# A change to a kernel

A Trainium2 kernel in Tile for eight cores. Each change is traced through the code before it is run; then its result is given, and at the end why.

## The inputs

From the reference program:

~~~python
D_MODEL = 1024
BATCH = 1
SEQ = 512
DEPTH = 2
N_MIXERS = 2
N_HGRN_LAYERS = (DEPTH + 1) // 2
N_ATTN_LAYERS = DEPTH // 2
HGRN_EXPAND = 128
HGRN_HEADS = D_MODEL // HGRN_EXPAND
HGRN_HEAD_K = HGRN_EXPAND
HGRN_HEAD_V = D_MODEL // HGRN_HEADS
HGRN_CHUNK = 32
ATTN_HEAD_DIM = 64
ATTN_HEADS = D_MODEL // (2 * ATTN_HEAD_DIM)
ATTN_BLOCK = 128
ROPE_THETA = 10000.0
MOE_GROUPS = 4
MOE_EXPERTS_PER_GROUP = 8
MOE_EXPERTS = MOE_GROUPS * MOE_EXPERTS_PER_GROUP
MOE_TOP_K = 2
MOE_FF = D_MODEL // 2
MOE_BLOCK = 256
DEEPNORM_ALPHA = (2 * DEPTH) ** 0.25
DEEPNORM_BETA = (8 * DEPTH) ** -0.25
NORM_EPS = 1e-5
kernel_name = "hybrid_hgrn2_diffattn_hmoe_deepnorm"
_drawn_inputs = setup_float32
def setup_float32(seed: int = 0) -> dict:
    key = jax.random.key(0)
    ks = jax.random.split(key, 24)
    D, F, E = D_MODEL, MOE_FF, MOE_EXPERTS
    nrm = lambda k, shape, s: jax.random.normal(k, shape, jnp.float32) * s
    hgrn_w_in = nrm(ks[6], (N_HGRN_LAYERS, D, 4 * D), D ** -0.5)
    hgrn_w_in = hgrn_w_in.at[:, :, 2 * D:3 * D].multiply(DEEPNORM_BETA)
    attn_w_in = nrm(ks[10], (N_ATTN_LAYERS, D, 3 * D), D ** -0.5)
    attn_w_in = attn_w_in.at[:, :, 2 * D:].multiply(DEEPNORM_BETA)
    return {
        "x": nrm(ks[0], (BATCH, SEQ, D), 1.0),
        "c": nrm(ks[1], (BATCH, D), 1.0),
        "ada_w": nrm(ks[2], (DEPTH, D, 6 * D), 0.5 * D ** -0.5),
        "ada_b": nrm(ks[3], (DEPTH, 6 * D), 0.02),
        "ln_g": 1.0 + nrm(ks[4], (DEPTH, 2, D), 0.02),
        "ln_b": nrm(ks[5], (DEPTH, 2, D), 0.02),
        "hgrn_w_in": hgrn_w_in,
        "hgrn_w_out": nrm(ks[7], (N_HGRN_LAYERS, D, D), DEEPNORM_BETA * D ** -0.5),
        "hgrn_lb": nrm(ks[8], (N_HGRN_LAYERS, HGRN_HEADS * HGRN_HEAD_K), 0.5),
        "hgrn_norm_w": 1.0 + nrm(ks[9], (N_HGRN_LAYERS, HGRN_HEAD_V), 0.02),
        "attn_w_in": attn_w_in,
        "attn_w_out": nrm(ks[11], (N_ATTN_LAYERS, D, D), DEEPNORM_BETA * D ** -0.5),
        "attn_lambda": nrm(ks[12], (N_ATTN_LAYERS, 4, ATTN_HEAD_DIM), 0.1),
        "attn_subln_w": 1.0 + nrm(ks[13], (N_ATTN_LAYERS, 2 * ATTN_HEAD_DIM), 0.02),
        "router_g_w": nrm(ks[14], (DEPTH, D, MOE_GROUPS), D ** -0.5),
        "router_g_b": nrm(ks[15], (DEPTH, MOE_GROUPS), 0.01),
        "router_e_w": nrm(ks[16], (DEPTH, D, E), D ** -0.5),
        "router_e_b": nrm(ks[17], (DEPTH, E), 0.01),
        "moe_w1": nrm(ks[18], (DEPTH, E, D, F), D ** -0.5),
        "moe_w3": nrm(ks[19], (DEPTH, E, D, F), D ** -0.5),
        "moe_w2": nrm(ks[20], (DEPTH, E, F, D), DEEPNORM_BETA * F ** -0.5),
    }
def setup_float32(seed=0):
    import zlib
    import numpy as np
    out = dict(_drawn_inputs(seed))
    spreads = {}
    factors = {'ada_b': 4.767,
     'hgrn_norm_w': 146.846,
     'attn_lambda': 8.0,
     'attn_subln_w': 110.116,
     'router_g_b': 198.155,
     'router_e_b': 168.593}
    for name, (base, spread) in spreads.items():
        noise = np.random.default_rng([zlib.crc32(name.encode()), seed]).standard_normal(out[name].shape)
        drawn = base * np.exp(spread * noise) if base else spread * noise
        out[name] = __import__('jax').numpy.asarray(drawn.astype(out[name].dtype))
    for name, factor in factors.items():
        out[name] = (out[name] * factor).astype(out[name].dtype)
    return out
def setup_inputs():
    return {k: jnp.asarray(v).astype(jnp.bfloat16) for k, v in setup_float32(0).items()}
~~~

## The kernel

This version passes the check below. Parts that the changes do not touch are left out, as marked.

~~~python
import math
import numpy as np
import ml_dtypes
from concourse import mybir
import concourse.bass as bass
from concourse.dve_ops import TENSOR_MUL_SAT
from concourse.kernels.custom_comms.mesh import tile_mesh_allgather_device, tile_mesh_alltoall_device
AF = mybir.ActivationFunctionType
ALU = mybir.AluOpType
AX = mybir.AxisListType
BF = mybir.dt.bfloat16
F32 = mybir.dt.float32
# ... lines 13 to 21 left out
def input_shard_spec():
    A = ("core_a", "core_b", "hbm")
    F4 = ("core_a", "core_b")
    return {"c": (None, A), "ada_w": (None, A, None),
            "moe_w1": (None, None, None, F4), "moe_w3": (None, None, None, F4),
            "moe_w2": (None, None, F4, None)}
def _consts():
# ... lines 29 to 36 left out
    add("ident", np.eye(128))
# ... lines 38 to 59 left out
def kernel(tc, ins, outs):
# ... lines 61 to 63 left out
    _body(tc, ins, outs, order)
def _body(tc, ins, outs, order):
    nc = tc.nc
    V, S_, T, GP = nc.vector, nc.scalar, nc.tensor, nc.gpsimd
# ... lines 68 to 73 left out
    with tc.sbuf_pool(name="sb", bufs=1) as sb, tc.sbuf_pool(name="ex", bufs=4) as ex:
        pid = nc.partition_id()
# ... lines 76 to 79 left out
        ident = C("ident")
# ... lines 81 to 97 left out
        awin = sb.tile([128, 8, 3, 128], BF, name="awin")
# ... lines 99 to 110 left out
        def bc(v, n=64):
            return v.unsqueeze(2).to_broadcast([128, 8, n])
        ewt = {}
        eslice = bass.ds
        paced, depth = [], [2]
# ... lines 116 to 118 left out
        V.memset(epsT[:], EPS)
        def pdma(out, in_, probe):
            if len(paced) >= depth[0]:
                j = len(paced) % 64
                nc.sync.dma_start(out=junk[:, j:j + 1], in_=paced[-depth[0]])
            nc.sync.dma_start(out=out, in_=in_)
            paced.append(probe)
        def gate(ap):
# ... lines 127 to 142 stand in the diff
            for a in range(0, 4, 2):
                e = bass.ds(h4 + (g * 8 + a), 2)
                pdma(w2[:, a:a + 2, :], ins["moe_w2"][i, e, :, :].rearrange("e f d -> f e d"), w2[0:1, a, 0:1])
        HV = []
        def half(r, dt):
            if dt == 0:
                HV.append((sb.tile([128, 8, 64], BF, name="rbf", tag="rbf"), sb.tile([128, 8, 64], BF, name="sqb", tag="sqb")))
            if dt % 4 == 3:
# ... lines 151 to 154 left out
        def warm(ps, n, tag="warm", bufs=1):
            wp = ps.tile([128, 512], F32, name="warm", tag=tag, bufs=bufs)[:, 0:256]
            for _ in range(n):
                T.matmul(wp, ident, consts[:, 0:256], start=True, stop=True)
        with tc.sbuf_pool(name="hpo", bufs=1) as ho:
# ... lines 160 to 163 left out
            with tc.sbuf_pool(name="ip", bufs=1) as ip:
                c_sb = ip.tile([128, 1], BF, name="c_sb")
                nc.sync.dma_start(out=c_sb[:], in_=ins["c"][0, :].rearrange("(p o) -> p o", o=1))
                nc.scalar.dma_start(out=consts[:, 0:NC0], in_=cdram[:, 0:NC0])
                aw = {}
                def load_aw(i, a):
                    aw[i, a] = ho.tile([128, 2048], BF, name="aw", tag="aw", bufs=3)
                    nc.sync.dma_start(out=aw[i, a][:], in_=ins["ada_w"][i, :, a * 2048:(a + 1) * 2048])
                load_aw(0, 0)
                vecB = ip.tile([96, 128], BF, name="vecB")
                nc.sync.dma_start(out=vecB[:], in_=ins["ada_b"][:, :].rearrange("i (t p) -> (i t) p", p=128))
                x_sb = ex.tile([128, 4, 1024], BF, name="x_sb", tag="w2")
                for q in range(4):
                    nc.sync.dma_start(out=x_sb[:, q, :], in_=ins["x"][0, q * 128:(q + 1) * 128, :])
# ... lines 178 to 185 left out
                V.tensor_tensor(cond[:, 1:2], cf[:], cond[:, 0:1], op=ALU.subtract)
                def modpart(mps, lhs, out):
# ... lines 188 to 192 left out
                    S_.copy(hi[:, :n], p[:, :n, 0])
# ... lines 194 to 199 left out
                warm(ps, 8, "pj", 3)
                modpart(ps, std(0, 0), mA[:])
                tile_mesh_allgather_device(tc, mAall[:], mA[:], "R p f -> S p R f", replica_groups=G)
                for s in (1, 0, 2, 3):
                    if s == 1:
                        gate(mA[0:1, 0:1])
                    nc.sync.dma_start(out=win[:, :, s, :], in_=ins["hgrn_w_in"][0, :, bass.ds(pid * 128 + s * 1024, 128)].rearrange("(k p) f -> p k f", p=128))
                nc.sync.dma_start(out=consts[:, NC0:], in_=cdram[:, NC0:])
                vecA = ip.tile([66, 128], BF, name="vecA")
                nc.sync.dma_start(out=vecA[64:65, :], in_=ins["hgrn_norm_w"][:, :])
                nc.sync.dma_start(out=vecA[65:66, :], in_=ins["attn_subln_w"][:, :])
                nc.sync.dma_start(out=vecA[0:32, :], in_=ins["ln_g"][:, :, :].rearrange("i j (t p) -> (i j t) p", p=128))
                nc.sync.dma_start(out=vecA[32:64, :], in_=ins["ln_b"][:, :, :].rearrange("i j (t p) -> (i j t) p", p=128))
                load_aw(0, 1)
                load_aw(0, 2)
                nc.sync.dma_start(out=slotid[:], in_=sdram[:, :])
                def load_small(i):
                    nc.sync.dma_start(out=vKb[:, i, 0:2, :], in_=ins["ada_b"][i, 3072:5120].rearrange("(c p k) -> p c k", c=2, p=128))
                    nc.sync.dma_start(out=vKb[:, i, 2, :], in_=ins["ln_g"][i, 0, :].rearrange("(p k) -> p k", p=128))
                    nc.sync.dma_start(out=vKb[:, i, 3, :], in_=ins["ln_b"][i, 0, :].rearrange("(p k) -> p k", p=128))
                    nc.sync.dma_start(out=wrb[i][:, :, 0:4], in_=ins["router_g_w"][i, :, :].rearrange("(k p) f -> p k f", p=128))
                    nc.sync.dma_start(out=wrb[i][:, :, 8:40], in_=ins["router_e_w"][i, :, :].rearrange("(k p) f -> p k f", p=128))
# ... lines 222 to 228 stand in the diff
                T.transpose(pv2[:], vecB[:], ident[0:96, 0:96])
                for q in range(4):
                    for dt in range(8):
                        T.transpose(xp[dt // 2][:, dt % 2, q * 128:(q + 1) * 128], x_sb[:, q, dt * 128:(dt + 1) * 128], ident)
                V.tensor_copy(vB[:], pv2[:])
                V.tensor_reduce(mod[:, 0:16], mAall[:].rearrange("p r f -> p f r"), axis=AX.X, op=ALU.add)
                V.tensor_tensor(mod[:, 0:16], mod[:, 0:16], vB[:, 0:16], op=ALU.add)
                V.tensor_scalar(mod[:, 8:16], mod[:, 8:16], 1.0, None, op0=ALU.add)
                for dt in range(8):
                    xv = xp[dt // 2][:, dt % 2, :]
                    if dt in (2, 5, 7):
                        S_.activation(hT[:, dt, :], xv, AF.Identity, bias=mod[:, dt:dt + 1], scale=mod[:, 8 + dt:9 + dt])
# ... lines 241 to 248 left out
                warm(ps, 4, "pj", 3)
# ... lines 250 to 253 left out
                S_.activation(KK[:], zp[:], AF.Sigmoid, scale=-1.0)
                for a in range(4):
                    V.tensor_scalar(xoA[:, 2 * a:2 * a + 2, :], xp[a][:, :, bass.ds(pid * 64, 64)], ALPHA, None, op0=ALU.mult)
                qp = proj(0)
                qb = ho.tile([128, 512], BF, name="qb", tag="qb")
                S_.copy(qb[:], qp[:])
# ... lines 260 to 266 left out
                S_.copy(vb[:], vp[:])
# ... lines 268 to 273 left out
                V.tensor_tensor(ad[:], pd[:], ident.unsqueeze(1).to_broadcast([128, 4, 128]), op=ALU.mult)
                pv = ps.tile([128, 66], BF, name="pv", tag="pv")
                T.transpose(pv[:], vecA[:], ident[0:66, 0:66])
                S_.copy(vA[:], pv[:])
                gp_ = proj(3)
                gs = ho.tile([128, 512], F32, name="gs", tag="gs")
                S_.activation(gs[:], gp_[:], AF.Sigmoid)
                gw = ho.tile([128, 512], F32, name="gw", tag="gw")
                S_.activation(gw[:], gp_[:], AF.Identity, scale=vA[:, 64:65])
# ... lines 283 to 287 left out
                def finish_mod_v(i):
                    if i == 0:
                        V.tensor_reduce(mBs[:, 0:48], mB0all[:].rearrange("p r f -> p f r"), axis=AX.X, op=ALU.add)
                        return
                    V.tensor_reduce(mBs[:, 48:112], mB1l[0][:].rearrange("p r f -> p f r"), axis=AX.X, op=ALU.add)
# ... lines 293 to 318 left out
            def router_prep_p(i):
# ... lines 320 to 323 left out
                GP.tensor_tensor(W[:], wf[:], A[:].unsqueeze(2).to_broadcast([128, 8, 40]), op=ALU.mult)
                Wp.append(W)
                GP.tensor_tensor(wf[:], wf[:], B[:].unsqueeze(2).to_broadcast([128, 8, 40]), op=ALU.mult)
                Ks.append(combine(vK[:, i, 2, :], vK[:, i, 3, :], modK[:, i, 1, :], modK[:, i, 0, :], "k%d" % i))
                wfs[i] = wf
            def router_prep_s(i):
                WS = sb.tile([128, 2, 40], F32, name="WS", tag="WS")
                V.tensor_reduce(WS[:, 0, :], Wp[i][:].rearrange("p k f -> p f k"), axis=AX.X, op=ALU.add)
                V.tensor_reduce(WS[:, 1, :], wfs[i][:].rearrange("p k f -> p f k"), axis=AX.X, op=ALU.add)
# ... lines 333 to 345 left out
            if True:
                wout = {}
                wout[0] = [ex.tile([128, 4, 1024], BF, name="wout0%d" % a, tag=tg) for a, tg in enumerate(("w1", "w3"))]
                for k in range(0, 4, 2):
                    pdma(wout[0][k // 4][:, k % 4:k % 4 + 2, :], ins["hgrn_w_out"][0, k * 128:(k + 2) * 128, :].rearrange("(k p) f -> p k f", p=128), wout[0][k // 4][0:1, k % 4, 0:1])
                for k in range(4, 8, 2):
                    pdma(wout[0][k // 4][:, k % 4:k % 4 + 2, :], ins["hgrn_w_out"][0, k * 128:(k + 2) * 128, :].rearrange("(k p) f -> p k f", p=128), wout[0][k // 4][0:1, k % 4, 0:1])
                nc.sync.dma_start(out=lp[:], in_=ins["attn_lambda"][0:1, :, :].rearrange("o a b -> o (a b)").partition_broadcast(128))
                if True:
# ... lines 355 to 365 left out
                    for li, h in enumerate(LEVELS):
# ... lines 367 to 378 left out
                        for _ in range(3):
                            T.matmul(wfill[:], ident, consts[:, 0:256], start=True, stop=True)
# ... lines 381 to 384 left out
                        fk = FV[:, :, 1].unsqueeze(2)
                        GP.tensor_tensor(K2[:, 0:n3, :], K2[:, 0:n3, :], fk[:, 0:n3, :].to_broadcast([128, n3, h]), op=ALU.mult)
                        V.tensor_tensor(Q2, Q2, FV[:, :, 0].unsqueeze(2).to_broadcast([128, nb, h]), op=ALU.mult)
                        V.tensor_tensor(K2[:, n3:nb, :], K2[:, n3:nb, :], fk[:, n3:nb, :].to_broadcast([128, nb - n3, h]), op=ALU.mult)
# ... lines 389 to 391 left out
                        V.tensor_tensor(al[:], pl[:], C("m%d" % h).unsqueeze(1).to_broadcast([128, 4, 64]), op=ALU.mult)
                        last = (OV, al)
                        if li == 5:
                            hi0 = ho.tile([128, 48], F32, name="hi", tag="hi", bufs=2)
                            S_.copy(hi0[:], mp_[:, :, 0])
                        if li == 6:
                            V.tensor_tensor(mB0[:], hi0[:], mp_[:, :, 1], op=ALU.add)
                            bcast_ag(c0, 0, mB0all[:], mB0[:], "R p f -> S p R f")
# ... lines 400 to 404 left out
                    for _ in range(4):
                        T.matmul(wfill[:], ident, consts[:, 0:256], start=True, stop=True)
                    a1 = ho.tile([128, 2, 128], BF, name="a1", tag="a1")
                    S_.copy(a1[:], p1[:])
# ... lines 409 to 415 left out
                    for _ in range(5):
                        T.matmul(wfill[:], ident, consts[:, 0:256], start=True, stop=True)
                    a2 = ho.tile([128, 2, 256], BF, name="a2", tag="ad")
                    S_.copy(a2[:], p2[:])
# ... lines 420 to 433 left out
                    for _ in range(26):
                        T.matmul(wfill[:], ident, consts[:, 0:256], start=True, stop=True)
                    for hh in range(2):
                        hs = slice(hh * 256, hh * 256 + 256)
                        S_.activation(rs[:, hs], sss[hh][:], AF.Ln, bias=epsT[:], scale=1.0 / 128)
                        S_.activation(rs[:, hs], rs[:, hs], AF.Exp, scale=-0.5)
# ... lines 440 to 442 left out
                r = sb.tile([128, 8, 64], F32, name="r", tag="r")
                def outproj(i, og, wo, xoA, r, nwarm):
                    oall = sb.tile([128, 8, 64], BF, name="oall", tag="oall")
                    with tc.collective(replica_groups=G, shared_outs=[oall[:]], sems=1) as cc:
                        inc = cc.remote_dma_broadcast_einops(oall[:], og[:].rearrange("p (s f) -> p s f", s=8), remote_sem=cc.sems[0], rearrange="R p S f -> S p R f")
                        if i == 0:
                            finish_mod_p(0)
# ... lines 450 to 457 stand in the diff
                        for dt in range(8):
                            yp = ps.tile([128, 512], F32, name="yp", tag="yp", bufs=5)
                            for k in range(8):
                                T.matmul(yp[:, 0:64], wo[k // 4][:, k % 4, dt * 128:(dt + 1) * 128], oall[:, k, :], start=(k == 0), stop=(k == 7))
                            V.scalar_tensor_tensor(r[:, dt, :], yp[:, 0:64], M(i, 2)[:, dt:dt + 1], xoA[:, dt, :], op0=ALU.mult, op1=ALU.add)
                            half(r, dt)
                outproj(0, og, wout[0], xoA, r, 0)
                X1 = [combineA(LNG(i, 0), LNB(i, 0), "x1%d" % i) for i in range(2)]
                X2 = combineA(LNG(0, 1), LNB(0, 1), "x2")
        def ln_rows(ps, r, halves, W=None, also=None):
# ... lines 468 to 474 left out
            for k in range(8):
                T.transpose(tr[k // 4][:, k % 4 * 128:k % 4 * 128 + 128], rbf[:, k, :], ident)
# ... lines 477 to 484 left out
            warm(ps, 9)
# ... lines 486 to 489 left out
            V.scalar_tensor_tensor(va, st[:, 37:38], 1.0 / 1024, m2, op0=ALU.mult, op1=ALU.subtract)
            V.tensor_scalar(va, va, 0.0, EPS, op0=ALU.max, op1=ALU.add)
            S_.activation(rs, va, AF.Ln)
            S_.activation(rs, rs, AF.Exp, scale=-0.5)
            V.scalar_tensor_tensor(nm, mu, -1.0, rs, op0=ALU.mult, op1=ALU.mult)
            return tr, st2, mu, rs, nm
        def norm_rows(tr, mu, rs, nm):
            zr = sb.tile([64, 1024], BF, name="zr", tag="zr")
            S_.activation(zr[:, 0:512], tr[0][:], AF.Identity, bias=nm, scale=rs)
            V.tensor_scalar(zr[:, 512:1024], tr[1][:], mu, rs, op0=ALU.subtract, op1=ALU.mult)
            return zr
        def moe(i, r, nwarm):
            rout = sb.tile([128, 8, 64], F32, name="rout", tag="r2")
            with tc.sbuf_pool(name="mp", bufs=1) as mp:
                zall = mp.tile([128, 4, 1024], BF, name="zall", tag="xw", bufs=3)
                wt = sb.tile([64, 16], BF, name="wt", tag="wt")
                wallA = mp.tile([128, 4, 8], BF, name="wallA")
                wallB = mp.tile([128, 4, 8], BF, name="wallB")
                xs = mp.tile([128, 8, 1024], BF, name="xs")
                zk = mp.tile([128, 4, 128], BF, name="zk", tag="t", bufs=2)
                xk = mp.tile([128, 512], BF, name="xk", tag="s", bufs=2)
                kab = mp.tile([128, 2], F32, name="kab")
                zp = mp.tile([64, 8, 128], BF, name="zp", tag="act", bufs=2)
                with tc.collective(replica_groups=G, shared_outs=[wallA[:], zall[:], wallB[:], zk[:], xs[:, :, 0:512]], sems=5) as cc, tc.psum_pool(name="psL", bufs=1) as ps:
# ... lines 514 to 518 left out
                    zr = sb.tile([64, 1024], BF, name="zr", tag="zr")
                    zq = zp[:].rearrange("t k p -> t p k")
                    S_.activation(zq[:, 0:64, :], tr[0][:].rearrange("t (p k) -> t p k", k=8), AF.Identity, bias=nm, scale=rs)
                    L = sb.tile([64, 40], F32, name="L", tag="L")
                    t_ = sb.tile([64, 40], F32, name="t_", tag="t_")
                    V.scalar_tensor_tensor(t_[:], cs[i][:], nm, bb[i][:], op0=ALU.mult, op1=ALU.add)
                    V.scalar_tensor_tensor(L[:], lg[:, 0:40], rs, t_[:], op0=ALU.mult, op1=ALU.add)
                    gx = sb.tile([64, 8], F32, name="gx", tag="gx")
                    gi = sb.tile([64, 8], mybir.dt.uint32, name="gi", tag="gi")
                    V.max(gx[:], L[:, 0:8])
                    V.max_index(gi[:], gx[:], L[:, 0:8])
                    gif = sb.tile([64, 1], F32, name="gif", tag="gif")
                    V.tensor_scalar(gif[:], gi[:, 0:1], 1.0, None, op0=ALU.add)
                    V.tensor_scalar(wt[:, 8:12], iota1[0:64, 0:4], gif[:], None, op0=ALU.is_equal)
                    V.tensor_scalar(wt[:, 12:16], iota1[0:64, 0:4], gif[:], None, op0=ALU.is_gt)
                    ainc = bcast_ag(cc, 0, wallA[:], wt[:, 8:16], "R (q p) f -> S (R p) q f", sizes={"q": 4})
                    V.tensor_scalar(zq[:, 64:128, :], tr[1][:].rearrange("t (p k) -> t p k", k=8), mu, rs, op0=ALU.subtract, op1=ALU.mult)
                    zv = zr[:].rearrange("t (p k) -> t p k", k=8)
                    S_.copy(zv[:, 0:64, :], zq[:, 0:64, :])
                    V.tensor_copy(zv[:, 64:128, :], zq[:, 64:128, :])
                    kinc = cc.remote_dma_broadcast_einops(zk[:], zp[:], remote_sem=cc.sems[3], rearrange="R (q p) S f -> S (R p) q f", sizes={"q": 4})
                    zinc = bcast_ag(cc, 1, zall[:], zr[:], "R (q p) f -> S (R p) q f", sizes={"q": 4})
# ... lines 541 to 560 stand in the diff
                    gTs = mp.tile([128, 1024], BF, name="gTs")
# ... lines 562 to 568 stand in the diff
                        T.matmul(cum[:, 0:4, :], ones, lt[:, q, :].unsqueeze(1).to_broadcast([128, 4, 4]), start=(q == 0), stop=False, skip_group_check=True)
                    for q in range(4):
                        for q2 in range(q):
                            T.matmul(cum[:, q, :], ones, goh[:, q2, :], start=False, stop=False, skip_group_check=True)
                        T.matmul(cum[:, q, :], C("tri"), goh[:, q, :], start=False, stop=True, skip_group_check=True)
                    for a, v in ((4, goh), (5, lt)):
                        for q in range(4):
                            T.matmul(cum[:, a, :], ones, v[:, q, :], start=(q == 0), stop=(q == 3), skip_group_check=True)
                    key = mp.tile([128, 4, 4], F32, name="key")
                    V.scalar_tensor_tensor(key[:], cum[:, 0:4, :], 1.0, goh, op0=ALU.add, op1=ALU.mult)
                    V.tensor_reduce(rank[:], key[:], axis=AX.X, op=ALU.add)
                    for q in range(4):
                        V.tensor_scalar(P[:, q, :], iota1[:], rank[:, q:q + 1], None, op0=ALU.is_equal)
# ... lines 582 to 610 stand in the diff
                    V.reduce_sum(den[:], pw[:], axis=AX.X)
                    V.tensor_tensor(den[:], den[:], gsum[:], op=ALU.mult)
# ... lines 613 to 618 stand in the diff
                S_.preload_act_table_set("silu_and_others")
                S_.activation(gTs[:, 512:1024], ident[:, 0:1].to_broadcast([128, 512]), AF.Identity, scale=0.0)
                ycomp = mp.tile([128, 1024, 8], BF, name="ycomp")
                h4 = (pid & 1) * 4
                wm = mp.tile([128, 4, 32, 4], BF, name="wm", tag="t", bufs=2)
                GP.tensor_copy(wm[:], wallB[:, :, bass.ds(h4, 4)].unsqueeze(2).to_broadcast([128, 4, 32, 4]))
                regs, offr = {}, {}
                psD = tc.psum_pool(name="psD", bufs=1)
# ... lines 627 to 638 left out
                xws, gws = {0: xs[:, :, 0:512]}, {0: gTs[:, 0:512]}
                acts = {}
                def window(g):
                    xws[g] = mp.tile([128, 8, 512], BF, name="xw", tag="xw", bufs=3)
                    for k in range(0, 8, 2):
                        GP.tensor_copy(xws[g][:, k:k + 2, :], xs[:, k:k + 2, bass.ds(offr["G", g], 512)])
                    gw_ = sb.tile([128, 512], BF, name="gw_", tag="rbf") if g == 3 else sb.tile([128, 512], BF, name="gw_", tag="zr") if g == 2 else mp.tile([128, 512], BF, name="gw_", tag="gw_")
                    GP.tensor_copy(gw_[:], gTs[:, bass.ds(offr["G", g], 512)])
                    gws[g] = gw_[:]
                if True:
                    def bank(name):
                        return ps.tile([128, 512], F32, name=name, tag="bank", bufs=4)
                    dn = [ps.tile([128, 512], F32, name="dn%d" % a) for a in range(3)]
                    for a in range(6):
                        T.matmul(dn[a % 3][:], ident, consts[:, 0:512], start=True, stop=True)
                    for k in range(4):
                        load_regs("V", V, k, True)
                        load_regs("S", S_, k, True)
                        load_regs("T", T, k, False)
# ... lines 658 to 673 stand in the diff
                        xsp = xss[0]
                        for k in range(k0, k0 + 4):
                            for q in range(4):
                                T.matmul(xsp[:, k, :], zall[:, q, k * 128:(k + 1) * 128], P[:, q, bass.ds(pid * 64, 64)], start=(q == 0), stop=(q == 3))
# ... lines 678 to 683 stand in the diff
                        if j == 0:
                            acts[g] = mp.tile([128, 4, 512], BF, name="act", tag="act", bufs=2)
                        act, xw, gw_ = acts[g], xws[g], gws[g]
                        h1, h3, gb = bank("h1"), bank("h3"), bank("gb")
                        for h, w in ((h1, w1), (h3, w3)):
                            for k in range(8):
                                T.matmul(h[:].shape_from_register(tr_), w[:, j, k, :], xw[:, k, :].shape_from_register(tr_), start=(k == 0), stop=(k == 7))
                        T.matmul(gb[:].shape_from_register(tr_), ident[:, j:j + 1].to_broadcast([128, 128]), gw_.shape_from_register(tr_), start=True, stop=True)
                        s = mp.tile([128, 512], BF, name="s", tag="s", bufs=2)
                        S_.activation(s[:].shape_from_register(ar), h1[:].shape_from_register(ar), AF.Silu)
                        t = mp.tile([128, 512], BF, name="t", tag="t", bufs=2)
# ... lines 695 to 698 left out
                    def down(g, dts):
                        w2 = ewt[i, g][2]
                        tr_ = regs["T", g]
                        stg = xs[:].rearrange("p k s -> p (k s)")[:, 0:4096].rearrange("p (s k) -> p s k", k=8)
                        for dt in dts:
                            p = dn[dt % 3]
                            for j in range(4):
                                T.matmul(p[:].shape_from_register(tr_), w2[:, j, dt * 128:(dt + 1) * 128], acts[g][:, j, :].shape_from_register(tr_), start=(j == 0), stop=(j == 3))
# ... lines 707 to 709 left out
                                o_, i_ = (stg if g else ycomp[:, 0:512, :])[:, :, dt].shape_from_register(regs[nm + "8", g]), p[:].shape_from_register(regs[nm, g])
                            else:
                                o_, i_ = ycomp[:, bass.ds(offr[nm, g], 512), dt], p[:]
                            d = S_.activation(o_, i_, AF.Identity) if w == 0 else V.tensor_copy(o_, i_)
                            if g < 3:
                                for x in evs[1 - w]:
                                    tc.declare_no_dep(d.ins, x, reason="the engines write other columns")
                                evs[w].append(d.ins)
# ... lines 718 to 727 stand in the diff
                        for q in range(4):
                            for a in range(2):
                                T.matmul(rv[:, :, q, :], rh[:, a, q:q + 1].to_broadcast([128, 128]), ident, start=(a == 0), stop=(a == 1))
                        S_.copy(rr_[:], rp_[:])
                    def back(q):
                        if i == 0:
                            V.tensor_scalar(PT[:, q, :], rr_[:], slotid[:, q:q + 1], None, op0=ALU.is_equal)
                            return
# ... lines 736 to 747 stand in the diff
                        for j in range(4):
                            up(g, j)
                            if g == 3 and j == 3:
                                S_.preload_act_table_set(LNEXP)
                            down(g - 1, (2 * j, 2 * j + 1))
                        if i == 0 and g == 1:
                            aw1 = [ex.tile([128, 2, 2048], BF, name="aw1", tag=tg) for tg in ("w1", "w3")]
                            for a in range(3):
                                pdma(aw1[a // 2][:, a % 2, :], ins["ada_w"][1, :, a * 2048:(a + 1) * 2048], aw1[a // 2][0:1, a % 2, 0:1])
                        if i == 0 and g == 2:
                            load_up(1, 0)
                            depth[0] = 2
                    yrecv = mp.tile([128, 8, 512], BF, name="yrecv", tag="xw", bufs=3)
# ... lines 761 to 767 left out
                    if i == 1:
                        for a, (nm, tg, nb) in enumerate((("gB", "xoA", 2), ("bB", "r", 1))):
                            t = sb.tile([64, 1024], BF, name=nm, tag=tg, bufs=nb)
                            nc.sync.dma_start(out=t[:], in_=ins[("ln_g", "ln_b")[a]][1, 1:2, :].partition_broadcast(64))
                            gb_rows.append(t)
                psD.__exit__(None, None, None)
                yinc = yc.remote_dma_broadcast_einops(yrecv[:], ycomp[:].rearrange("p s k -> p (s k)")[:, 0:4096].rearrange("p (s f) -> p s f", s=8), remote_sem=yc.sems[0], rearrange="R p S f -> S p R f")
                with tc.psum_pool(name="psE", bufs=1) as ps:
                    if i == 0:
# ... lines 777 to 783 left out
                        hi1 = mp.tile([128, 64], F32, name="hi1", tag="gw_")
                        S_.copy(hi1[:], mp_[:, :, 0])
                        V.tensor_tensor(mB1[:], hi1[:], mp_[:, :, 1], op=ALU.add)
                        bcast_ag(yc, 1, mB1l[0][:], mB1[:], "R p f -> S p R f")
# ... lines 788 to 791 left out
                    warm(ps, 16 if i == 0 else 28)
                    yv = yrecv[:].rearrange("p r (f k) -> p r k f", k=8)
                    for dt in range(8):
                        yp = ps.tile([128, 512], F32, name="yp2", tag="yp2", bufs=4)
                        for rr in range(8):
                            T.matmul(yp[:, 0:64], ident, yv[:, rr, dt, :], start=(rr == 0), stop=(rr == 7))
# ... lines 798 to 804 left out
        with tc.sbuf_pool(name="ap", bufs=1) as ap:
            wout1 = ap.tile([128, 8, 1024], BF, name="wout1")
            zall2 = ap.tile([128, 4, 1024], BF, name="zall2")
            with tc.collective(replica_groups=G, shared_outs=[zall2[:]], sems=1) as cc, tc.psum_pool(name="psM", bufs=1) as ps:
                tr, _, mu, rs, nm = ln_rows(ps, r, HV[-1])
                zr = norm_rows(tr, mu, rs, nm)
                finish_mod_v(1)
                H2.append(combine(LNG(0, 1), LNB(0, 1), M(1, 1), M(1, 0), "h2", V))
                zinc = bcast_ag(cc, 0, zall2[:], zr[:], "R (q p) f -> S (R p) q f", sizes={"q": 4})
                cc.wait_inc(cc.sems[0], zinc, acquire=[zall2[:]])
# ... lines 815 to 823 left out
            gate(zall2[0:1, 0, 0:1])
            depth[0] = 3
            for k in range(0, 8, 2):
                pdma(wout1[:, k:k + 2, :], ins["attn_w_out"][0, k * 128:(k + 2) * 128, :].rearrange("(k p) f -> p k f", p=128), wout1[0:1, k, 0:1])
            load_down(1, 0)
            load_up(1, 1)
            load_down(1, 1)
# ... lines 831 to 834 left out
            V.tensor_reduce(lsum[:], lpm[:], axis=AX.X, op=ALU.add)
            lexp = ap.tile([128, 2], F32, name="lexp")
            S_.activation(lexp[:], lsum[:], AF.Exp)
            nlam = ap.tile([128, 1], F32, name="nlam")
            V.tensor_tensor(nlam[:], lexp[:, 1:2], lexp[:, 0:1], op=ALU.subtract)
# ... lines 840 to 845 left out
            with tc.psum_pool(name="psF", bufs=4) as ps:
                HA, HB = H2[0]
                warm(ps, 25, "o", 4)
# ... lines 849 to 852 left out
                for k in range(8):
                    p = sp("ht", BF, [128, 4, 128])
                    for q in range(4):
                        T.transpose(p[:, q, :], zall2[:, q, k * 128:(k + 1) * 128], ident)
# ... lines 857 to 859 left out
                    else:
                        S_.activation(hv, p[:], AF.Identity, bias=HB[:, k:k + 1], scale=HA[:, k:k + 1])
                qkv = ap.tile([128, 4, 384], BF, name="qkv")
                for q in range(4):
                    p = sp("pqkv")
                    for k in range(8):
                        T.matmul(p[:, 0:384], hall[:, k, q * 128:(q + 1) * 128], awin[:, k, :, :].rearrange("p s f -> p (s f)"), start=(k == 0), stop=(k == 7))
                    if q % 2:
                        V.tensor_copy(qkv[:, q, :], p[:, 0:384])
                    else:
                        S_.copy(qkv[:, q, :], p[:, 0:384])
                Pm2 = ap.tile([128, 4, 64], BF, name="Pm2")
                V.tensor_copy(Pm2[:], PT[:, :, bass.ds(pid * 64, 64)])
                tbs, rots = [], []
                def unperm(sl):
# ... lines 875 to 878 left out
                    S_.copy(tb[:], p[:])
# ... lines 880 to 884 left out
                def rope(m):
# ... lines 886 to 888 left out
                    if m:
                        rt = ap.tile([128, 512], BF, name="rt")
                        S_.copy(rt[:], rots[m][:])
# ... lines 892 to 907 left out
                xs = ps.tile([128, 8, 64], F32, name="xs2", tag="o", bufs=4)
                def own2(ks):
                    for k in ks:
                        for q in range(4):
                            T.matmul(xs[:, k, :], zall2[:, q, k * 128:(k + 1) * 128], Pm2[:, q, :], start=(q == 0), stop=(q == 3))
# ... lines 913 to 922 left out
                S_.copy(vb[:, :, 0:128], vp[:].rearrange("p (q f) -> p q f", q=4))
# ... lines 924 to 1034 left out
        with tc.sbuf_pool(name="fp", bufs=1) as fp, tc.psum_pool(name="psG", bufs=1) as ps:
            fall = fp.tile([128, 4, 1024], BF, name="fall")
            cm = tc.collective(replica_groups=G, shared_outs=[fall[:, q, :] for q in range(4)], sems=4)
            cc = cm.__enter__()
            tr, _, mu, rs, nm = ln_rows(ps, r, HV[-1])
            zf = fp.tile([64, 1024], F32, name="zf")
            zr = fp.tile([64, 1024], BF, name="zrf")
# ... lines 1042 to 1049 left out
            for q in range(4):
                cc.wait_inc(cc.sems[q], finc[q], acquire=[fall[:, q, :]])
# ... lines 1052 to 1059 left out
~~~

## The check

Each version is built for the chip and then run in the instruction-level simulator with its race detector on. The run must end, and the outputs must be finite and agree with the reference within bounds. A version can fail by a data race, a semaphore race, a deadlock, NaN or inf, wrong values, a read of memory that it has not written, or a refusal by the build. The simulator fills memory that was never written with NaN and refuses most reads of bytes that still belong to an earlier tile. Tile gives a tile its slot at its first write; tiles of one tag take their slots in the order in which the code first writes them, while other ready work may be reordered; a deadlock over slots is found when the kernel is built. The race detector takes semaphore waits and drains, with what follows from them, as order. Queue order serves between TensorE's matmuls and transposes, except in the row-tile case below; on another engine it does not order a compute instruction's write after an earlier compute instruction's read, whatever the distance. It also counts as data races, when nothing orders them, two engines on one PSUM bank and 32-partition quadrant, reads included; two matmuls from different row tiles of one tiling mode into one bank and quadrant; and two Pool instructions in which different Q7 cores both read or both write the same 16 partitions, the cores being counted from each operand's start partition. A wait on an engine's compute instruction covers its earlier compute instructions. Most reads of SBUF or PSUM bytes last written under another tensor's name are refused, padding included.

## Change 1, to the kernel above

~~~diff
--- before.py
+++ after.py
@@ -127,16 +127,20 @@
             nc.sync.dma_start(out=(junk if ap.dtype == BF else junk32)[0:1, 0:1], in_=ap)
         def bcast_ag(cc, k, out, in_, pat, **kw):
             return cc.remote_dma_broadcast_einops(out, in_, remote_sem=cc.sems[k], repeat=pat, **kw)
-        def load_up(i, g):
+        def load_up(i, g, part=(0, 2)):
             h4 = (pid & 1) * 4
+            if (i, g) not in ewt:
+                alloc_up(i, g)
+            w1, w3, w2 = ewt[i, g]
+            for a in part:
+                e = bass.ds(h4 + (g * 8 + a), 2)
+                pdma(w1[:, a:a + 2, :, :].rearrange("p e k f -> p e (k f)"), ins["moe_w1"][i, e, :, :].rearrange("e (p k) f -> p e (k f)", p=128), w1[0:1, a, 0, 0:1])
+                pdma(w3[:, a:a + 2, :, :].rearrange("p e k f -> p e (k f)"), ins["moe_w3"][i, e, :, :].rearrange("e (p k) f -> p e (k f)", p=128), w3[0:1, a, 0, 0:1])
+        def alloc_up(i, g):
             w1 = ex.tile([128, 4, 8, 128], BF, name="w1")
             w3 = ex.tile([128, 4, 8, 128], BF, name="w3")
             w2 = ex.tile([128, 4, 1024], BF, name="w2")
             ewt[i, g] = (w1, w3, w2)
-            for a in range(0, 4, 2):
-                e = bass.ds(h4 + (g * 8 + a), 2)
-                pdma(w1[:, a:a + 2, :, :].rearrange("p e k f -> p e (k f)"), ins["moe_w1"][i, e, :, :].rearrange("e (p k) f -> p e (k f)", p=128), w1[0:1, a, 0, 0:1])
-                pdma(w3[:, a:a + 2, :, :].rearrange("p e k f -> p e (k f)"), ins["moe_w3"][i, e, :, :].rearrange("e (p k) f -> p e (k f)", p=128), w3[0:1, a, 0, 0:1])
         def load_down(i, g):
             h4 = (pid & 1) * 4
             w2 = ewt[i, g][2]
@@ -222,7 +226,6 @@
                     nc.sync.dma_start(out=rb[i][:, 0:4], in_=ins["router_g_b"][i:i + 1, :].partition_broadcast(64))
                     nc.sync.dma_start(out=rb[i][:, 8:40], in_=ins["router_e_b"][i:i + 1, :].partition_broadcast(64))
                 load_small(0)
-                load_small(1)
                 xp = [ps.tile([128, 2, 512], BF, name="xtp", tag=("xtp", "xtp", "oT", "modp")[a], bufs=(2, 2, 1, 1)[a]) for a in range(4)]
                 vB = sb.tile([128, 96], F32, name="vB")
                 pv2 = ps.tile([128, 96], BF, name="pv2", tag="pv")
@@ -450,8 +453,9 @@
                             router_prep_p(0)
                         cc.wait_inc(cc.sems[0], inc, acquire=[oall[:]])
                     if i == 0:
+                        load_up(0, 0, (0,))
                         gate(og[0:1, 0:1])
-                        load_up(0, 0)
+                        load_up(0, 0, (2,))
                     with tc.psum_pool(name="psC", bufs=1) as ps:
                         if nwarm:
                             warm(ps, nwarm)
@@ -541,20 +545,23 @@
                     KA, KB = Ks[i]
                     V.tensor_copy(kab[:, 0:1], KA[:, bass.ds(pid, 1)])
                     V.tensor_copy(kab[:, 1:2], KB[:, bass.ds(pid, 1)])
-                    if True:
-                        gate(zr[0:1, 512:513])
-                    depth[0] = 3
-                    if i == 1:
-                        for g in (2, 3):
-                            load_up(1, g)
-                            load_down(1, g)
-                    else:
-                        load_down(0, 0)
-                        for g in range(1, 4):
-                            load_up(0, g)
-                            load_down(0, g)
-                        for s in range(3):
-                            pdma(awin[:, :, s, :], ins["attn_w_in"][0, :, bass.ds(pid * 128 + s * 1024, 128)].rearrange("(k p) f -> p k f", p=128), awin[0:1, 0, s, 0:1])
+                    goh = wt[:, 8:12]
+                    gn = sb.tile([64, 1], F32, name="gn", tag="gn")
+                    S_.mul(gn[:], gx[:, 0:1], -1.0)
+                    ge = sb.tile([64, 4], F32, name="ge", tag="ge")
+                    gsum = sb.tile([64, 1], F32, name="gsum", tag="gsum")
+                    S_.activation(ge[:], L[:, 0:4], AF.Exp, bias=gn[:], accum_out=gsum[:])
+                    es = sb.tile([64, 4, 8], F32, name="es", tag="es")
+                    V.tensor_tensor(es[:], L[:, 8:40].rearrange("p (g c) -> p g c", g=4), goh.unsqueeze(2).to_broadcast([64, 4, 8]), op=ALU.mult)
+                    el = sb.tile([64, 8], F32, name="el", tag="el")
+                    V.tensor_reduce(el[:], es[:].rearrange("p g c -> p c g"), axis=AX.X, op=ALU.add)
+                    top = sb.tile([64, 8], F32, name="top", tag="top")
+                    V.max(top[:], el[:])
+                    tn = sb.tile([64, 1], F32, name="tn", tag="tn")
+                    V.tensor_scalar(tn[:], top[:, 0:1], -1.0, None, op0=ALU.mult)
+                    pe = sb.tile([64, 8], F32, name="pe", tag="pe")
+                    S_.activation(pe[:], el[:], AF.Exp, bias=tn[:])
+                    S_.activation(xs[:, :, 512:1024], ident[:, 0:1].unsqueeze(2).to_broadcast([128, 8, 512]), AF.Identity, scale=0.0)
                     cc.wait_inc(cc.sems[0], ainc, acquire=[wallA[:]])
                     goh = wallA[:, :, 0:4]
                     lt = wallA[:, :, 4:8]
@@ -562,7 +569,6 @@
                     rank = mp.tile([128, 4], F32, name="rank")
                     P = mp.tile([128, 4, 512], BF, name="P", tag="act", bufs=2)
                     ci = mp.tile([1, 8], I32, name="ci")
-                    S_.activation(xs[:, :, 512:1024], ident[:, 0:1].unsqueeze(2).to_broadcast([128, 8, 512]), AF.Identity, scale=0.0)
                     warm(ps, 11)
                     cum = ps.tile([128, 6, 4], F32, name="cum")
                     for q in range(4):
@@ -582,29 +588,6 @@
                     V.tensor_scalar(ci[:, 0:4], cum[0:1, 4, :], 1.0, None, op0=ALU.max)
                     V.tensor_copy(ci[:, 4:8], cum[0:1, 5, :])
                     cc.wait_inc(cc.sems[3], kinc, acquire=[zk[:]])
-                    warm(ps, 4)
-                    gk = ps.tile([128, 512], F32, name="gk")
-                    for q in range(4):
-                        T.matmul(gk[:], zk[:, q, :], P[:, q, :], start=(q == 0), stop=(q == 3))
-                    V.tensor_scalar(xk[:], gk[:], kab[:, 0:1], kab[:, 1:2], op0=ALU.mult, op1=ALU.add)
-                    xinc = bcast_ag(cc, 4, xs[:, :, 0:512], xk[:], "R p f -> S p R f")
-                    warm(ps, nwarm)
-                    goh = wt[:, 8:12]
-                    gn = sb.tile([64, 1], F32, name="gn", tag="gn")
-                    S_.mul(gn[:], gx[:, 0:1], -1.0)
-                    ge = sb.tile([64, 4], F32, name="ge", tag="ge")
-                    gsum = sb.tile([64, 1], F32, name="gsum", tag="gsum")
-                    S_.activation(ge[:], L[:, 0:4], AF.Exp, bias=gn[:], accum_out=gsum[:])
-                    es = sb.tile([64, 4, 8], F32, name="es", tag="es")
-                    V.tensor_tensor(es[:], L[:, 8:40].rearrange("p (g c) -> p g c", g=4), goh.unsqueeze(2).to_broadcast([64, 4, 8]), op=ALU.mult)
-                    el = sb.tile([64, 8], F32, name="el", tag="el")
-                    V.tensor_reduce(el[:], es[:].rearrange("p g c -> p c g"), axis=AX.X, op=ALU.add)
-                    top = sb.tile([64, 8], F32, name="top", tag="top")
-                    V.max(top[:], el[:])
-                    tn = sb.tile([64, 1], F32, name="tn", tag="tn")
-                    V.tensor_scalar(tn[:], top[:, 0:1], -1.0, None, op0=ALU.mult)
-                    pe = sb.tile([64, 8], F32, name="pe", tag="pe")
-                    S_.activation(pe[:], el[:], AF.Exp, bias=tn[:])
                     pw = sb.tile([64, 8], F32, name="pw", tag="pw")
                     den = sb.tile([64, 1], F32, name="den", tag="den")
                     V.scalar_tensor_tensor(pw[:], el[:], top[:, 1:2], pe[:], op0=ALU.is_ge, op1=ALU.mult)
@@ -613,6 +596,28 @@
                     V.reciprocal(den[:], den[:])
                     V.tensor_scalar(wt[:, 0:8], pw[:], den[:], None, op0=ALU.mult)
                     winc = bcast_ag(cc, 2, wallB[:], wt[:, 0:8], "R (q p) f -> S (R p) q f", sizes={"q": 4})
+                    warm(ps, 4)
+                    gk = ps.tile([128, 512], F32, name="gk")
+                    for q in range(4):
+                        T.matmul(gk[:], zk[:, q, :], P[:, q, :], start=(q == 0), stop=(q == 3))
+                    V.tensor_scalar(xk[:], gk[:], kab[:, 0:1], kab[:, 1:2], op0=ALU.mult, op1=ALU.add)
+                    xinc = bcast_ag(cc, 4, xs[:, :, 0:512], xk[:], "R p f -> S p R f")
+                    if True:
+                        gate(xk[0:1, 0:1])
+                    depth[0] = 3
+                    if i == 1:
+                        for g in (2, 3):
+                            load_up(1, g)
+                            load_down(1, g)
+                    else:
+                        load_down(0, 0)
+                        for g in range(1, 4):
+                            load_up(0, g)
+                            load_down(0, g)
+                        for s in range(3):
+                            pdma(awin[:, :, s, :], ins["attn_w_in"][0, :, bass.ds(pid * 128 + s * 1024, 128)].rearrange("(k p) f -> p k f", p=128), awin[0:1, 0, s, 0:1])
+                        load_small(1)
+                    warm(ps, nwarm)
                     cc.wait_inc(cc.sems[2], winc, acquire=[wallB[:]])
                     cc.wait_inc(cc.sems[1], zinc, acquire=[zall[:]])
                     cc.wait_inc(cc.sems[4], xinc, acquire=[xs[:, :, 0:512]])
@@ -658,16 +663,10 @@
                         if k:
                             load_off("V", V, k)
                             load_off("S", S_, k)
-                    gp_ = bank("gp_")
-                    for q in range(4):
-                        T.matmul(gp_[:], wm[:, q].rearrange("p a b -> p (a b)"), P[:, q, :], start=(q == 0), stop=(q == 3))
-                    S_.copy(gTs[:, 0:512], gp_[:])
                     xo = sb.tile([128, 8, 64], F32, name="xo", tag="xoA", bufs=2)
                     XA, XB = X1[i]
                     for g in range(1, 4):
                         load_off("G", GP, g)
-                    window(1)
-                    window(2)
                     def own(k0):
                         if k0 == 0:
                             xss.append(ps.tile([128, 8, 64], F32, name="xsp", tag="xsp"))
@@ -678,6 +677,16 @@
                         if k0:
                             V.tensor_tensor(xo[:], xsp[:], bc(XA[:]), op=ALU.mult)
                     xss = []
+                    own(0)
+                    own(4)
+                    rh = mp.tile([128, 2, 4], BF, name="rh")
+                    rr_ = sb.tile([128, 512], F32, name="rr_", tag="r")
+                    V.tensor_copy(rh[:, 0, :], rank[:])
+                    V.tensor_tensor(rh[:, 1, :], rank[:], rh[:, 0, :], op=ALU.subtract)
+                    gp_ = bank("gp_")
+                    for q in range(4):
+                        T.matmul(gp_[:], wm[:, q].rearrange("p a b -> p (a b)"), P[:, q, :], start=(q == 0), stop=(q == 3))
+                    S_.copy(gTs[:, 0:512], gp_[:])
                     def up(g, j):
                         w1, w3, _ = ewt[i, g]
                         tr_, vr, ar = regs["T", g], regs["V", g], regs["S", g]
@@ -718,10 +727,6 @@
                             elif dt % 4 == 3:
                                 V.tensor_copy(ycomp[:, bass.ds(offr["V", 3], 512), dt - 3:dt + 1], stg[:, :, dt - 3:dt + 1])
                     evs = [[], []]
-                    rh = mp.tile([128, 2, 4], BF, name="rh")
-                    rr_ = sb.tile([128, 512], F32, name="rr_", tag="r")
-                    V.tensor_copy(rh[:, 0, :], rank[:])
-                    V.tensor_tensor(rh[:, 1, :], rank[:], rh[:, 0, :], op=ALU.subtract)
                     def ranks():
                         rp_ = ps.tile([128, 512], F32, name="rp_", tag="xsp")
                         rv = rp_[:].rearrange("m (r q j) -> m r q j", r=8, q=4)
@@ -736,12 +741,11 @@
                         V.scalar_tensor_tensor(PT[:, q, :], rr_[:], slotid[:, q:q + 1], iota1[:], op0=ALU.is_equal, op1=ALU.mult, accum_out=tkf[:, q:q + 1])
                         if q == 3:
                             V.tensor_scalar(tid[:], tkf[:], -1.0, None, op0=ALU.add)
+                    window(1)
+                    window(2)
+                    ranks()
+                    window(3)
                     for j in range(4):
-                        if j < 2:
-                            own(4 * j)
-                        elif j == 2:
-                            ranks()
-                            window(3)
                         up(0, j)
                     GP.tensor_tensor(xo[:], xo[:], bc(XB[:]), op=ALU.add)
                     for g in range(1, 4):
~~~

### Trace

1. Hunks in order.
 - a: `load_up` gains `part=(0, 2)`; allocation moves to `alloc_up`. Tags w1, w3, w2 of `ex`, 4 slots each.
 - b: `load_small(1)` leaves the prologue. Buffers `vKb[:, 1]`, `wrb[1]`, `rb[1]`.
 - c: in `outproj(0)`, half of `load_up(0, 0)` goes ahead of `gate(og[0:1, 0:1])`.
 - d: in `moe`, the weight loads and `gate(zr...)` go; the expert softmax and the zero fill of `xs[:, :, 512:1024]` take their place.
 - e: the zero fill leaves its old place.
 - f: `gk`, `xk`, `xinc` and the softmax leave their old place.
 - g: after `winc` come `gk`, `xk`, `xinc`, `gate(xk[0:1, 0:1])`, the loads and `load_small(1)`.
 - h: `gp_` and windows 1 and 2 move down.
 - i: `own(0)`, `own(4)`, `rh`, `gp_` come before `up`.
 - j, k: `rh` leaves its old place; windows 1, 2, `ranks()` and window 3 run before the four `up(0, j)`.

2. Hunk a. `alloc_up` is defined after `load_up`, but both are names of `_body`, and the first call is in `outproj`. Trip a=0 issues w1 and w3 for experts 0 and 1; trip a=2 issues those for 2 and 3. The old range(0, 4, 2) gave the same. `load_up(0, 0, (0,))` allocates; `load_up(0, 0, (2,))` finds (0, 0) in `ewt` and reuses the tiles, so no slot is taken twice and all four experts are written. This hunk closes.

3. Hunk c. Does the earlier write to w1 hit live data? Tag w1 is first written as wout00, (0,0), (0,1), (0,2), (0,3), aw1, (1,0), (1,1), (1,2), (1,3). With 4 slots, (0,0) takes a fresh one. The probe of its first `pdma`, at depth 2, is `paced[-2]`, a written `wout[0][1]` element; the a=2 call probes w1 of a=0, just written. The gate only delays, so no value depends on it. Closed by the slot count.

4. Hunk d, names. `goh = wt[:, 8:12]` is read by `es`, then `goh = wallA[:, :, 0:4]` rebinds it before `cum` and `key`, which need 128 partitions. The lines moved after that (`pw`, `den`, `wt[:, 0:8]`) do not use `goh`. Inputs of the moved softmax: `gx` by `V.max`, `L` by `scalar_tensor_tensor`, `wt[:, 8:12]` by `is_equal`, all earlier. `wt[:, 0:8]` is still written after the send of `wt[:, 8:16]` was traced, on other bytes. No unwritten read here.

5. Hunks d and e, zero fill. Could the fill collide with the remote writes into `xs`? The fill covers columns 512 to 1023 of each k; the shared output is `xs[:, :, 0:512]`. For k=0 the bytes are 1024 to 2047 against 0 to 1023. Disjoint. The operand shapes [128, 8, 512] are unchanged and `ident` is finite, so scale 0 gives 0.

6. Hunks f and g, semaphores. Sends are now 0 (`ainc`), 3 (`kinc`), 1 (`zinc`), 2 (`winc`), 4 (`xinc`); waits remain 0, 3, 2, 1, 4. Each of the five semaphores has one broadcast and one wait. Can a core wait for something its peers cannot send? `winc` needs `wt[:, 0:8]`, made from local data; `xinc` needs `zk` (sem 3, sent before any wait) and `P` (sem 0, likewise). Waits 2, 1, 4 come after all five sends. No cycle, and no increment meets a wait of another index.

7. `gate(xk[0:1, 0:1])`: `xk` is BF, so `junk` takes it; `xk` is written by `V.tensor_scalar` just before. Tag "s" has 2 slots: `xk` in one, the first `s` in the other; the second `s` waits until one of the two is released, and `xk`'s release includes the gate and the broadcast. Both are issued with no dependence on `up`. Loads behind the gate on the sync queue: w1 of (0,3) needs wout00's slot, last read in `outproj`; w2 of (0,3) needs `x_sb`'s, last read in the transposes. For i=1, (1,2) and (1,3) reuse slots of (0,3) and aw1, finished earlier. `up(0, 0)` waits on the w1 loads but nothing ahead of these loads waits on `up`. No deadlock.

8. Hunk b. Who reads the group 1 small data, and when? The printed reads are indexed by i: `vK[:, i, 2, :]`, `Wp[i]`, `wfs[i]`. `router_prep_p(0)` is called in `outproj`, before the moved load, and touches index 0 where printed. Layer 1 needs modulation sums from `mB1`, which is sent in psE of `moe(0)`, after `load_small(1)`. The conversion of `vKb` to `vK`, and the pools of `vKb`, `wrb`, `rb`, are among lines left out: one conversion over both layers before `moe(0)` would read unwritten bytes. No printed line does so, and the suspicion stays open as the largest residual.
 `load_small` itself is a local of `_body`, reachable from nested `moe`, and runs once, only under i == 0. The columns 4:8 of `wrb` and `rb` are outside its writes, as before.

9. Hunk i, `own`. It reads `zall` (wait on sem 1) and `P`. `xsp` is one bank: for each k the four q matmuls finish their group before the next k starts, so the flag clear of the Trainium skill's PSUM page harms no open group. V then reads `xsp` into `xo`. psD holds 4 "bank", 3 dn and 1 xsp, 8 banks, as before.

10. Hunk i, `gp_`. `S_.copy(gTs[:, 0:512], gp_[:])` now precedes windows 1 to 3 in code order, and these read `gTs[:, off:off+512]`; columns 512 up were filled with zeros before. `xs` columns are likewise all written. Every window byte has a writer.

11. Slots of tag "xw" (3): `zall`, xw1, xw2, then xw3, then `yrecv`. xw3 needs `zall` released. Its last reads are in `own(4)`, now earlier than all windows, so window 3 only waits for TensorE work that waits for nothing on Pool but `wm`, copied earlier on Pool. `own` itself needs no result of the windows. `yrecv` takes xw1's slot after `up(1, 3)`. The order of first writes is unchanged.

12. `ranks()` before `up(0, 0)`. `rp_` shares tag "xsp" with one slot: it waits for the V read in `own(4)`, and on `rh`, whose V instructions follow that read. `rr_` is copied by ScalarE into tag "r" of `sb`. `rh` is written from `rank`, a finished V result, and its tile is its own. V, T and S each go forward: xo, rh, rp_, rr_. No loop.

13. `down` writes `stg`, the first four k of `xs`. All three windows and the `up(0, j)` reads of `xs[:, :, 0:512]` come earlier in code, so they see gathered tokens and Tile orders the overwrite after them. `acts[0]` takes `zp`'s "act" slot and `acts[1]` takes `P`'s, whose last printed readers, `own` and `gp_`, are now both earlier than `up(0, 0)`. `gw_` for g=2 takes "zr" after the `zinc` send is done, and for g=3 "rbf" after its transposes; both predecessors are consumed before psD.

14. `GP.tensor_tensor(xo[:], ...)` still follows window 3 and `own(4)`'s write of `xo`. Adjacent Pool copies use the same partitions per core, and none reads what another Q7 core wrote. GPSIMD touches no PSUM in any moved line.

15. Weighing. The printed lines leave no race, slot cycle, lost semaphore or wrong operand. The riskiest new access is the later write of `vKb[:, 1]`, `wrb[1]` and `rb[1]`; the i-indexed reads and the late arrival of `mB1` support it, while the conversion to `vK` is unseen. If it failed, the likely form would be a read of unwritten memory. The forecast is a pass, with that reservation.

Verdict before the run: it passes the check (chance of passing: 68 in 100).

### Result

The version passed the check.

## Why change 1 passed

A near version read memory that it had not written, or went out of bounds:

~~~text
concourse.bass_interp.WorkerFailure: Worker process crashed during simulation: 2 (exit code 1), 3 (exit code 1), 5 (exit code 1)
Worker 2 raised RuntimeError: Attempt to read data for sbuf tensor gTs_924 (id: 125) accessed memory that's partially uninitialized
(The other workers' errors are in this exception's `raised`, and on stderr.)
~~~

From that version to this one (the hunks that bear on the fault; 4 others are left out):

~~~diff
--- before.py
+++ after.py
@@ -663,6 +668,4 @@
                     for g in range(1, 4):
                         load_off("G", GP, g)
-                    window(1)
-                    window(2)
                     def own(k0):
                         if k0 == 0:
@@ -739,4 +742,6 @@
                         if q == 3:
                             V.tensor_scalar(tid[:], tkf[:], -1.0, None, op0=ALU.add)
+                    window(1)
+                    window(2)
                     ranks()
                     window(3)
~~~

The easiest break was the read of `gTs` in `window`. Columns 512 to 1023 are zeroed by `S_.activation(gTs[:, 512:1024], ...)`, but columns 0 to 511 have one printed writer, `S_.copy(gTs[:, 0:512], gp_[:])`. Change 1 moves that copy after `own(0)` and `own(4)`. `GP.tensor_copy(gw_[:], gTs[:, bass.ds(offr["G", g], 512)])` reads 512 columns at a runtime offset, so any offset below 512 touches the copy's columns.

The near version still had `window(1)` and `window(2)` right after the `load_off("G", GP, g)` loop, before the copy in code order. A read traced before its writer has no dependence on it. The message says a read of `gTs_924` met memory "partially uninitialized", which fits zeros from column 512 up and nothing below. No printed hunk moves the copy, and the only other printed read of `gTs`, `gws[0]` in `up(0, j)`, stands below it, so the faulting read is the one in `window`. Workers 2, 3 and 5 are listed; the message does not say why only those.

This version calls both windows after `def back`, below the copy, just before `ranks()`, and `window(3)` follows. Tile then sees write before read and orders Pool after ScalarE. In the kernel before the change the copy already stood above `window(1)`. The deciding rule, from the check and the message, is that for most reads, a `GP.tensor_copy` such as the one in `window` among them, the bytes need a writer before the first read.

On a chip. No chip run of this version is shown, and a pass in the simulator leaves that open.

The trace in hindsight. The forecast was right. Step 10 decided it: the copy into `gTs[:, 0:512]` precedes windows 1 to 3, and the rest was zeroed. Step 8 says of `load_small` that it "runs once, only under i == 0"; false: the printed code calls it twice, `load_small(0)` in the prologue and `load_small(1)` in `moe`, and only the second is under i == 0. Step 7's "(1,2) and (1,3) reuse slots of (0,3) and aw1" holds for tags w1 and w3 only; `aw1` takes no w2 slot, so by the printed tiles their w2 slots come from (0,2) and (0,3), which are also finished by then. Recounting the slot orders of w1, xw and act, the send and wait orders 0, 3, 1, 2, 4 and 0, 3, 2, 1, 4, and the eight banks agrees with the code. Step 8's doubt over `vK` rested on left-out lines; the pass settles it for the simulator. Step 15 ranked that doubt above the `gTs` order, where the near version broke.

To carry over. When a change moves the producer of part of a tile later, check that every reader at a runtime offset into that tile moves below it too, even if the other part is already filled.
